# A change to a kernel

A Trainium2 kernel in raw Bass. Each change is traced through the code before it is run; then its result is given, and at the end why.

## The inputs

From the reference program:

~~~python
D_MODEL = 1024
BATCH = 1
SEQ = 256
DEPTH = 2
N_MIXERS = 3
D_FF = 2816
RMS_EPS = 1e-6
S5_WIDTH = D_MODEL
S5_GROUP = 16
S5_GROUPS = S5_WIDTH // S5_GROUP
S5_STATE = 64
S5_CHUNK = 128
S5_DT_MIN = 1e-3
S5_DT_MAX = 1e-1
SB_HEAD_DIM = 64
SB_HEADS = D_MODEL // SB_HEAD_DIM
SB_BLOCK = 128
LRU_WIDTH = D_MODEL
LRU_BLOCK_WIDTH = 256
LRU_BLOCKS = LRU_WIDTH // LRU_BLOCK_WIDTH
LRU_CONV = 4
LRU_C = 8.0
N_S5 = len(range(0, DEPTH, N_MIXERS))
N_SB = len(range(1, DEPTH, N_MIXERS))
N_LRU = len(range(2, DEPTH, N_MIXERS))
kernel_name = "hybrid_s5_stickbreak_rglru_macaron"
~~~

The reference program's inputs, by name, type and shape:

~~~text
x: float32 [1, 256, 1024]
ffn1_norm: float32 [2, 1024]
ffn1_w_in: float32 [2, 1024, 5632]
ffn1_w_out: float32 [2, 2816, 1024]
mix_norm: float32 [2, 1024]
ffn2_norm: float32 [2, 1024]
ffn2_w_in: float32 [2, 1024, 5632]
ffn2_w_out: float32 [2, 2816, 1024]
final_norm: float32 [1024]
s5_w_in: float32 [1, 1024, 1024]
s5_lam_re: float32 [1, 64, 64]
s5_lam_im: float32 [1, 64, 64]
s5_log_dt: float32 [1, 64]
s5_b_re: float32 [1, 64, 64, 16]
s5_b_im: float32 [1, 64, 64, 16]
s5_c_re: float32 [1, 64, 16, 64]
s5_c_im: float32 [1, 64, 16, 64]
s5_d: float32 [1, 1024]
s5_w_out: float32 [1, 1024, 2048]
sb_w_qkv: float32 [1, 1024, 3072]
sb_w_out: float32 [1, 1024, 1024]
lru_w_in: float32 [0, 1024, 2048]
lru_conv_w: float32 [0, 4, 1024]
lru_conv_b: float32 [0, 1024]
lru_w_a: float32 [0, 4, 256, 256]
lru_b_a: float32 [0, 4, 256]
lru_w_x: float32 [0, 4, 256, 256]
lru_b_x: float32 [0, 4, 256]
lru_lambda: float32 [0, 1024]
lru_w_out: float32 [0, 1024, 1024]
~~~

## The kernel

This version passes the check below. Parts that the changes do not touch are left out, as marked.

~~~python
import math
from contextlib import ExitStack
import concourse.bass as bass
from concourse import mybir
F32, F32R, BF16, I32 = mybir.dt.float32, mybir.dt.float32r, mybir.dt.bfloat16, mybir.dt.int32
ALU = mybir.AluOpType
ACT = mybir.ActivationFunctionType
P = 128
SEQ = 256
D = 1024
DF = 2816
KB = D // P
# ... lines 13 to 15 left out
RING = 4
FFN_UNITS = 3 * NF
S5_IN, S5_OUT = KB, 2 * KB
FFN_BASE = [0, FFN_UNITS + S5_IN + S5_OUT]
S5_BASE = FFN_UNITS
# ... lines 21 to 27 left out
assert (NF - 2) % BODY == 0 and (3 * BODY) % RAW == 0 and (3 * BODY) % RING == 0
STEP_ARRAYS, S5_ARRAYS = 4, 5
GROUP, STATE = 16, 64
PAIRS = 32
CH = 2 * GROUP
STEPS = 4
# ... lines 34 to 39 stand in the diff
WARM_UP = 12
ROTATIONS = [(0, 1), (2, 3), (4, 5), (6, 7), (8, 9), (10, 11)]
assert 2 ** len(ROTATIONS) == CHUNKS
HEAD = 64
# ... lines 44 to 50 left out
def trunk(nc, x_in, gains, wstream, lam_re, lam_im, log_dt, b_re, b_im, c_re, c_im, skip, out):
    with ExitStack() as ctx:
        def sb(name, shape, dt=F32):
            return ctx.enter_context(nc.sbuf_tensor(name, shape, dt))
        def sem(name):
            return ctx.enter_context(nc.semaphore(name))
        raw = sb("raw", [P, RAW, D])
        w_hi = sb("w_hi", [P, RING, D], F32R)
        w_lo = sb("w_lo", [P, RING, D], F32R)
        x = sb("x", [P, KB, SEQ])
        g_hi = sb("g_hi", [P, KB, SEQ], F32R)
        g_lo = sb("g_lo", [P, KB, SEQ], F32R)
        h_hi = sb("h_hi", [P, 2, SEQ], F32R)
# ... lines 64 to 69 stand in the diff
        eps = sb("eps", [P, 1])
        ident = sb("ident", [P, P])
        par = sb("par", [P, 20, PAIRS])
        par_i = sb("par_i", [P, PAIRS], I32)
        skip_col = sb("skip_col", [P, BLOCKS])
        with nc.sbuf_tensor("low_part", [P, 4096], F32) as low:
# ... lines 76 to 78 left out
        with nc.sbuf_tensor("s5_memory", [P, 26 * 1024], F32) as arena:
# ... lines 80 to 88 left out
        dense = [arena[:, 4096 + 2048 * k:6144 + 2048 * k].rearrange("p (a j h) -> p a j h", a=PAIRS, j=STEPS)
                 for k in range(2)]
        powers = arena[:, 2048:2560].rearrange("p (w j r a) -> p w j r a", w=2, j=STEPS, r=2)
        pool_par = arena[:, 2560:2816].rearrange("p (k w r a) -> p k w r a", k=2, w=2, r=2)
        skip_diag = ssq[:, 0:BLOCKS * CH].rearrange("p (k c) -> p k c", k=BLOCKS)
        rot = arena[:, 16384:20480].rearrange("p (r a c) -> p r a c", r=2, a=PAIRS)
        rho = arena[:, 20480:22528].rearrange("p (a c) -> p a c", a=PAIRS)
# ... lines 96 to 102 stand in the diff
        az = sb("az", [P, 2, 2, 384])
        ez = sb("ez", [P, 2, 384])
        sp_ = sb("softplus", [P, 2, 384])
        sp_hi = sb("sp_hi", [P, 2, 384], F32R)
        sp_lo = sb("sp_lo", [P, 2, 384], F32R)
        wts = sb("wts", [P, 2, 384])
        neg = sb("neg", [P, 2, P])
# ... lines 110 to 117 left out
        acc = ctx.enter_context(nc.psum_tensor("acc", [P, 4, 512], F32))
        gu = ctx.enter_context(nc.psum_tensor("gu", [P, 2, 512], F32))
        mx = ctx.enter_context(nc.psum_tensor("mx", [P, 2, 512], F32))
        raw_in = [sem(f"raw_in{s}") for s in range(RAW)]
        hi_ready, lo_ready, unit_done = sem("hi_ready"), sem("lo_ready"), sem("unit_done")
        x_loaded = [sem(f"x_loaded{h}") for h in range(KB // 2)]
        first_half = [sem(f"first_half{unit}") for unit in range(2)]
        half_hi, half_lo, ones_ready = sem("half_hi"), sem("half_lo"), sem("ones_ready")
        gain_loaded, s5_loaded, steps_loaded = sem("gain_loaded"), sem("s5_loaded"), sem("steps_loaded")
        x_ready, ghi_ready, g_ready = sem("x_ready"), sem("ghi_ready"), sem("g_ready")
        sq_ready, sq_added = sem("sq_ready"), sem("sq_added")
        sum_ready, rstd_ready = sem("sum_ready"), sem("rstd_ready")
        root_ready = sem("root_ready")
        acc_ready = sem("acc_ready")
        gu_scaled, silu_ready, h_ready = sem("gu_scaled"), sem("silu_ready"), sem("h_ready")
        hhi_ready, hlo_ready = sem("hhi_ready"), sem("hlo_ready")
        const_ready, eps_ready = sem("const_ready"), sem("eps_ready")
        par_ready, par_act, par_dve = sem("par_ready"), sem("par_act"), sem("par_dve")
        powers_ready, dense_ready, padded = sem("powers_ready"), sem("dense_ready"), sem("padded")
# ... lines 137 to 147 stand in the diff
        rcol_done, rcol_ready, v_ready = sem("rcol_done"), sem("rcol_ready"), sem("v_ready")
        att_const, qk_ready, logits_done = sem("att_const"), sem("qk_ready"), sem("logits_done")
        az_ready, ez_ready, ln_ready = sem("az_ready"), sem("ez_ready"), sem("ln_ready")
        sp_ready, arg_done = sem("sp_ready"), sem("arg_done")
        wts_ready, o_done = sem("wts_ready"), sem("o_done")
        dve_step, pool_step = sem("dve_step"), sem("pool_step")
        xg_ready, y_ready, stored = sem("xg_ready"), sem("y_ready"), sem("stored")
        def z_of(q):
            return u[:, QP * q:QP * (q + 1), :].rearrange("p a c -> p (a c)").rearrange(
                "p (j i h) -> p j i h", j=STEPS, i=4)
        def turned_z(q):
# ... lines 159 to 172 stand in the diff
            return dst, src
        def turned_state(k):
            return (state_in[k // 8][:, 4 * (k % 8):4 * (k % 8) + 4, :],
                    mx[:, k % 2, :].rearrange("p (a s) -> p a s", a=4))
        def out_bank(cb):
            return (gu, mx)[cb // 2 % 2][:, cb % 2, 0:SEQ]
# ... lines 179 to 219 left out
        def _(act):
            def split_hi(unit, s_raw, s_ring, known=None):
                act.wait_ge(raw_in[s_raw], 16 * (known if known is not None else unit // RAW + 1))
                if not isinstance(unit, int) or unit >= RING:
                    act.wait_ge(unit_done, unit - RING + 1)
                act.activation(w_hi[:, s_ring, :], raw[:, s_raw, :], ACT.Copy).then_inc(hi_ready, 1)
# ... lines 226 to 232 left out
            def round_h(n, f):
                act.wait_ge(h_ready, NF * n + f + 1)
                act.activation(h_hi[:, f % 2, :], tmp[:, f % 2, 3, :], ACT.Copy).then_inc(hhi_ready, 1)
            def root(n):
                act.wait_ge(sum_ready, n + 1)
                if n == 0:
                    act.wait_ge(eps_ready, 1)
                else:
# ... lines 241 to 246 stand in the diff
                silu(n, 0)
                round_h(n, 0)
                split_after(FFN_BASE[n] + 1)
            def ffn_second(n):
# ... lines 251 to 256 left out
            def ffn_turn(n, i):
                base = FFN_BASE[n]
                for m in range(BODY):
                    g0 = gate_unit(base, 2 + m)
                    f0 = NF * n + 2 + m
                    for k in range(3):
                        if k == 1:
# ... lines 264 to 267 left out
                            act.activation(h_hi[:, m % 2, :], tmp[:, m % 2, 3, :],
                                           ACT.Copy).then_inc(hhi_ready, 1)
# ... lines 270 to 279 left out
            def scaled_block(n, d):
# ... lines 281 to 285 left out
                act.activation(g_hi[:, d, :], x[:, d, :], ACT.Copy,
                               scale=gain[:, n, d:d + 1]).then_inc(ghi_ready, 1)
            def squared_pair(n, p):
                two = x[:, 2 * p:2 * p + 2, :].rearrange("p k t -> p (k t)")
                if p == 0:
                    if n:
                        act.wait_ge(sum_ready, n)
                    dst = ssq[:, :]
                else:
                    if p == 3:
                        act.wait_ge(sq_added, 3 * n + 1)
                    dst = two_squares(p)
                act.activation(dst, two, ACT.Square).then_inc(sq_ready, 1)
# ... lines 299 to 302 left out
            def norm(n):
                for d in range(KB):
                    norm_block(n, d)
# ... lines 306 to 314 left out
            def read_turned(k):
                act.wait_ge(turned, k + 1)
                act.activation(*turned_state(k), ACT.Copy).then_inc(turned_read, 1)
            def read_kernels(half):
                act.wait_ge(zeroed, 1)
                act.wait_ge(kernels_done, half + 1)
                for a in range(2):
                    for j in range(STEPS):
                        last = act.activation(*toep_block(half, a, j), ACT.Copy)
                last.then_inc(toep_act, 1)
# ... lines 325 to 339 left out
                if 8 <= late < 16:
                    read_turned(late + 1)
                split_after(g0 + 2)
# ... lines 343 to 363 stand in the diff
                def gelu(q):
                    act.wait_ge(y_done, q + 1)
                    act.activation(z_of(q), acc[:, q, :].rearrange("p (i j h) -> p j i h", i=4, j=STEPS),
                                   ACT.Gelu_apprx_tanh).then_inc(z_ready, 1)
                def round_z(q):
                    act.wait_ge(z_turned, q + 1)
                    act.activation(m_hi[:, 2 * q:2 * q + 2, :].rearrange("p t (c j) -> p t c j", j=STEPS),
                                   turned_z(q), ACT.Copy).then_inc(m_hi_ready, 2)
# ... lines 372 to 379 left out
                for cb in range(KB):
# ... lines 381 to 383 left out
                    act.wait_ge(unit_done, b + KB + 2 * cb + 2)
# ... lines 385 to 388 left out
            def attention():
# ... lines 390 to 396 left out
                def values(t, half):
                    act.activation(v[:, t, 512 * half:512 * half + 512], acc[:, 2 * t + half, :], ACT.Copy,
                                   scale=r_col[:, t:t + 1]).then_inc(v_ready, 1)
# ... lines 400 to 443 left out
            def last_squares():
                for d in range(KB):
                    act.wait_ge(x_ready, 5 * KB + d + 1)
                    act.activation(squares_out[:, d, :], x[:, d, :], ACT.Square).then_inc(sq_ready, 1)
            act.dma_start(gain[:, :, :], gains).then_inc(gain_loaded, 16)
            for h in range(2):
                half = slice(D // 2 * h, D // 2 * (h + 1))
                for unit in range(2):
                    act.wait_ge(raw_in[unit] if h else first_half[unit], 16)
                    act.activation(w_hi[:, unit, half], raw[:, unit, half],
                                   ACT.Copy).then_inc(hi_ready if h else half_hi, 1)
# ... lines 455 to 460 left out
            squared_pair(0, 3)
# ... lines 462 to 464 left out
            s5_exponentials()
            ffn_first(0, 0)
            s5_angles()
# ... lines 468 to 478 stand in the diff
                ffn_first(n, (2, 3, 5)[n - 1])
                ffn_second(n)
                ffn_loop(n, 0, TURNS - (n == 3))
                if n == 3:
                    ffn_turn(n, TURNS - 1)
                else:
                    norm(n + 2)
# ... lines 486 to 491 left out
        def _(dve):
            count = [0]
            def step(ins):
                count[0] += 1
                ins.then_inc(dve_step, 1)
                dve.wait_ge(dve_step, count[0])
            def split_lo(n):
                dve.wait_ge(hi_ready, n + 1)
                dve.tensor_tensor(w_lo[:, n % RING, :], raw[:, n % RAW, :], w_hi[:, n % RING, :].bitcast(F32),
                                  ALU.subtract).then_inc(lo_ready, 1)
# ... lines 502 to 551 left out
            def root(n):
                dve.wait_ge(root_ready, n + 1)
                dve.reciprocal(rstd[:, :], rstd[:, :]).then_inc(rstd_ready, 1)
                dve.wait_ge(rstd_ready, n + 1)
# ... lines 556 to 566 left out
            def norm(n, layer):
                for bank in range(5):
                    if bank < 4:
                        ffn_update(layer, bank)
                    if bank:
                        dve.wait_ge(x_ready, KB * (n - 1) + 2 * bank)
                        low_part(n, 2 * bank - 2)
                        low_part(n, 2 * bank - 1)
            def s5_product(k):
# ... lines 576 to 578 left out
                each = lambda x_: x_.unsqueeze(2).broadcast_to([P, PAIRS, STEPS, GROUP])
# ... lines 580 to 592 left out
            def s5_rotation(k, r):
                n = 2 ** k
                t = [rot_tmp[:, i, :, 0:n] for i in range(2)]
                re, im = rot[:, 0, :, 0:n], rot[:, 1, :, 0:n]
# ... lines 597 to 604 left out
            def read_kernels(half):
                dve.wait_ge(zeroed, 1)
                dve.wait_ge(kernels_done, half + 1)
                for a in range(2, 4):
                    for j in range(STEPS):
                        last = dve.tensor_copy(*toep_block(half, a, j))
                last.then_inc(toep_dve, 1)
            def prep_turn(f):
# ... lines 613 to 623 left out
                if 0 <= f - FIRST_ROTATED < 4:
                    if f == FIRST_ROTATED:
                        dve.wait_ge(rot_started, 1)
                    s5_rotation(SMALL_ROTATIONS + (f - FIRST_ROTATED) // 2, (f - FIRST_ROTATED) % 2)
                    if f == FIRST_ROTATED + 3:
                        dve.sem_inc(rot_ready, 1)
# ... lines 630 to 675 stand in the diff
                lo, hi = m
                for t in range(2):
                    last = dve.tensor_tensor(lo[:, t], turned_z(q)[:, t], hi[:, t].bitcast(F32), ALU.subtract)
# ... lines 679 to 705 stand in the diff
                s5_low(3)
                for cb in range(KB):
                    split_after(b + KB + 2 * cb)
                    dve.wait_ge(sg_ready, cb + 1)
                    if cb >= 2:
                        dve.wait_ge(x_ready, KB + cb - 1)
                    dve.tensor_tensor(tmp[:, cb % 2, 3, :], gu[:, cb % 2, 0:SEQ], tmp[:, cb % 2, 2, :],
                                      ALU.mult).then_inc(mix_read, 1)
                    dve.wait_ge(mix_read, cb + 1)
                    dve.tensor_tensor(x[:, cb, :], x[:, cb, :], tmp[:, cb % 2, 3, :], ALU.add).then_inc(x_ready, 1)
# ... lines 716 to 719 left out
            def attention():
# ... lines 721 to 727 left out
                dve.tensor_copy(r_col[:, :], mx[:, 0, 0:2]).then_inc(rcol_ready, 1)
                def scale_qk(cb):
                    dve.wait_ge(unit_done, b + KB + 2 * cb + 2)
# ... lines 731 to 764 left out
                for cb in range(KB):
                    dve.wait_ge(unit_done, b + 3 * KB + cb + 1)
                    dve.tensor_tensor(x[:, cb, :], x[:, cb, :], out_bank(cb), ALU.add).then_inc(x_ready, 1)
# ... lines 768 to 772 left out
            dve.memset(eps[:, :], EPS).then_inc(eps_ready, 1)
            for h in range(2):
                half = slice(D // 2 * h, D // 2 * (h + 1))
                for unit in range(2):
                    dve.wait_ge(hi_ready if h else half_hi, unit + 1)
                    dve.tensor_tensor(w_lo[:, unit, half], raw[:, unit, half], w_hi[:, unit, half].bitcast(F32),
                                      ALU.subtract).then_inc(lo_ready if h else half_lo, 1)
# ... lines 780 to 784 left out
            dve.wait_ge(par_ready, 1)
            dve.reciprocal(par[:, 11, :], par[:, 18, :]).then_inc(par_dve, 1)
            ffn_second(0)
            for f in PREP_TURNS:
                prep_turn(f)
            norm(1, 0)
            split_after(FFN_BASE[0] + FFN_UNITS - 2)
            split_after(FFN_BASE[0] + FFN_UNITS - 1)
            s5_mixer()
            for n in (1, 2, 3):
                ffn_first(n, (2, 3, 5)[n - 1])
                ffn_second(n)
                ffn_loop(n, 0, TURNS - (n == 3))
                if n == 3:
                    ffn_turn(n, TURNS - 1)
                else:
                    norm(n + 2, n)
# ... lines 802 to 812 left out
            for d in range(0, KB, 2):
                two = g_out[:, d:d + 2, :]
                dve.tensor_tensor(two, two, rstd[:, :].unsqueeze(1).broadcast_to([P, 2, SEQ]),
                                  ALU.mult).then_inc(y_ready, 1)
        @block.tensor
        def _(pe):
            def three(dst, unit_slot, cols, hi, lo, start, stop, check=False):
                a, b_ = w_hi[:, unit_slot, cols], w_lo[:, unit_slot, cols]
# ... lines 821 to 831 stand in the diff
                        pe.wait_ge(lo_ready, n + 2)
                    pe.wait_ge(ready, first + kb + 1)
                    for r in range(2):
                        mm = three(bank[:, SEQ * r:SEQ * (r + 1)], (n + r) % RING, slice(P * kb, P * kb + P),
                                   hi[:, kb, :], lo[:, kb, :], kb == 0 and r == 0, kb == KB - 1, check=True)
                        if kb == KB - 1:
                            mm.then_inc(unit_done, 1)
            def down_unit(s, m, first=False, last_block=False):
                for d in range(KB):
                    mm = three(acc[:, d // 2, SEQ * (d % 2):SEQ * (d % 2 + 1)], s, slice(P * d, P * d + P),
                               h_hi[:, m, :], h_lo[:, m, :], first and d % 2 == 0, last_block, check=True)
                    if last_block and d % 2 and d < KB - 1:
                        mm.then_inc(acc_ready, 1)
                mm.then_inc(unit_done, 1)
            def squares(n):
                pe.wait_ge(sq_added, 3 * (n + 1))
                pe.matmul(mx[:, 1, 0:SEQ], ones[:, :], ssq[:, 0:SEQ], start=True, stop=False)
                mm = pe.matmul(mx[:, 1, 0:SEQ], ones[:, :], ssq[:, SEQ:2 * SEQ], start=False, stop=True)
                mm.then_inc(sum_ready, 1)
            def ffn_first(n, norm_index):
# ... lines 852 to 860 left out
                else:
                    for pair in range(KB // 2):
                        for r in range(2):
                            pe.wait_ge(lo_ready if pair >= 2 else half_lo, r + 1)
                            for kb in (2 * pair, 2 * pair + 1):
                                pe.wait_ge(g_ready, kb + 1)
                                mm = three(gu[:, 0, SEQ * r:SEQ * (r + 1)], r, slice(P * kb, P * kb + P),
# ... lines 868 to 907 left out
            def turn(k):
# ... lines 909 to 920 left out
                for a in range(4):
                    mm = pe.transpose(mx[:, k % 2, P * a:P * (a + 1)], b_pow[:, k // 8, 4 * (k % 8) + a, :],
                                      ident[:, :])
                mm.then_inc(turned, 1)
            def kernels(half):
# ... lines 926 to 928 left out
                for k in range(4 * half, 4 * half + 4):
# ... lines 930 to 940 left out
                    for a in range(4):
                        mm = pe.matmul(mx[CH * a:CH * (a + 1), half, at:at + CH], ident[:, CH * a:CH * (a + 1)],
                                       skip_diag[:, k, :], start=False, stop=True, skip_group_check=True)
                mm.then_inc(kernels_done, 1)
            def prep_turn(f):
# ... lines 946 to 961 left out
                    turn(late + 1)
                if f == KERNEL_TURN:
                    kernels(1)
# ... lines 965 to 972 stand in the diff
                for a in range(QP):
                    for r in range(2):
# ... lines 975 to 981 stand in the diff
            def y_of(q, a):
# ... lines 983 to 991 stand in the diff
                                       start=False, stop=r == 1, skip_group_check=True)
                mm.then_inc(y_done, 1)
            def s5_turn(q):
                pe.wait_ge(z_ready, q + 1)
                zq = u[:, QP * q:QP * (q + 1), :].rearrange("p a c -> p (a c)")
                for j in range(STEPS):
                    mm = pe.transpose(acc[:, q, P * j:P * (j + 1)], zq[:, P * j:P * (j + 1)], ident[:, :])
                mm.then_inc(z_turned, 1)
            PASSES = ("hi*hi", "hi*lo", "lo*hi")
            def value_gate(cb, kbs, passes, first=False, last=False):
                n = S5_BASE + KB + 2 * cb
                for kb in kbs:
                    pe.wait_ge(m_hi_ready, kb + 1)
                    if "hi*lo" in passes:
                        pe.wait_ge(m_ready, kb + 1)
                    if kb == kbs[0]:
                        pe.wait_ge(lo_ready if "lo*hi" in passes else hi_ready, n + 2)
                    for r in range(2):
                        for p in passes:
                            w_, m_ = (w_lo if p[:2] == "lo" else w_hi), (m_lo if p[3:] == "lo" else m_hi)
                            w = w_[:, (n + r) % RING, P * kb:P * kb + P]
                            mm = pe.matmul(gu[:, cb % 2, SEQ * r:SEQ * (r + 1)], w, m_[:, kb, :],
                                           start=first and kb == kbs[0] and r == 0 and p == passes[0],
                                           stop=last and kb == kbs[-1] and p == passes[-1], skip_group_check=True)
                        if last and kb == kbs[-1]:
# ... lines 1017 to 1039 stand in the diff
                pe.wait_ge(inflow_read, 3)
                early, late = range(4), range(4, KB)
                value_gate(0, early, ("hi*hi", "lo*hi"), first=True)
                value_gate(1, early, ("hi*hi",), first=True)
# ... lines 1044 to 1057 left out
            def output_unit(dst, s):
                for kb in range(KB):
                    mm = three(dst, s, slice(P * kb, P * kb + P), m_hi[:, kb, :], m_lo[:, kb, :],
                               kb == 0, kb == KB - 1)
                mm.then_inc(unit_done, 1)
            def attention():
                b = ATT_BASE
                for kb in range(KB):
# ... lines 1066 to 1068 left out
                    for t in range(2):
                        gh, gl = g_hi[:, kb, P * t:P * (t + 1)], g_lo[:, kb, P * t:P * (t + 1)]
                        for half in range(2):
# ... lines 1072 to 1074 left out
                            dst = acc[:, 2 * t + half, :]
                            pe.matmul(dst, gh, w_hi[:, s, cols], start=kb == 0, stop=False)
                            pe.matmul(dst, gh, w_lo[:, s, cols], start=False, stop=False)
                            mm = pe.matmul(dst, gl, w_hi[:, s, cols], start=False, stop=kb == KB - 1)
# ... lines 1079 to 1082 left out
                for t in range(2):
                    mm = pe.matmul(mx[:, 0, t:t + 1], rstd[0:1, P * t:P * (t + 1)], ones[0:1, 0:1],
                                   start=True, stop=True)
                mm.then_inc(rcol_done, 1)
                def project(cb, r):
                    n = b + KB + 2 * cb + r
                    pe.wait_ge(lo_ready, n + 1)
                    if cb >= 2:
                        pe.wait_ge(qk_ready, cb - 1)
                    column_unit(gu[:, cb % 2, SEQ * r:SEQ * (r + 1)], n % RING)
# ... lines 1093 to 1204 left out
        def _(pool):
            count = [0]
            def step(ins):
                count[0] += 1
                ins.then_inc(pool_step, 1)
                pool.wait_ge(pool_step, count[0])
            def norm(n):
                for p in range(1, KB // 2):
                    pool.wait_ge(sq_ready, 4 * n + p + 1)
                    if p > 1:
                        pool.wait_ge(sq_added, 3 * n + p - 1)
                    pool.tensor_tensor(ssq[:, :], ssq[:, :], two_squares(p), ALU.add).then_inc(sq_added, 1)
# ... lines 1217 to 1238 left out
            def s5_powers():
# ... lines 1240 to 1263 left out
                for k in range(STEPS - 1):
                    src, dst = both(k), both(k + 1)
# ... lines 1266 to 1270 left out
            def s5_angle_powers():
# ... lines 1272 to 1275 left out
                src = (12, 13)
                for dst in [(12, 13)] + ROTATIONS:
# ... lines 1278 to 1281 left out
                    src = dst
            def s5_skip():
                pool.wait_ge(s5_loaded, 16 * S5_ARRAYS)
                pool.wait_ge(sum_ready, 1)
                for a in range(4):
                    rows = slice(CH * a, CH * (a + 1))
# ... lines 1288 to 1294 left out
            def s5_pad(i):
                pool.wait_ge(dense_ready, i + 1)
                dst = (b_pow, state_out)[i // 2].rearrange("p r a (j c) -> p r a j c", j=STEPS)
                for g2 in range(2):
                    rows, cols = slice(STATE * g2, STATE * (g2 + 1)), slice(GROUP * g2, GROUP * (g2 + 1))
                    pool.tensor_copy(dst[rows, i % 2, :, :, cols], dense[i % 2][rows]).then_inc(padded, 1)
                    pool.wait_ge(padded, 2 * i + g2 + 1)
            def s5_tables():
# ... lines 1303 to 1306 left out
                for k in range(SMALL_ROTATIONS):
                    n = 2 ** k
                    t = [rot_tmp[:, r, :, 0:n] for r in range(2)]
                    re, im = rot[:, 0, :, 0:n], rot[:, 1, :, 0:n]
# ... lines 1311 to 1313 left out
                    step(pool.tensor_tensor(rot[:, 0, :, n:2 * n], t[0], t[1], ALU.subtract))
                    step(pool.tensor_tensor(t[0], im, l_re, ALU.mult))
                    step(pool.tensor_tensor(t[1], re, l_im, ALU.mult))
                    step(pool.tensor_tensor(rot[:, 1, :, n:2 * n], t[0], t[1], ALU.add))
                pool.sem_inc(rot_started, 1)
                pool.wait_ge(turned, 16)
# ... lines 1320 to 1338 stand in the diff
                step(pool.memset(big[:, :], 0.0))
                step(pool.affine_select(out=neg[:, 0, :], in_=neg[:, 1, :], compare_op=ALU.is_ge, fill=0.0, base=0,
                                        pattern=[[-1, P]], channel_multiplier=1))
                step(pool.tensor_copy(neg_r[:, :, :], neg[:, :, :]))
# ... lines 1343 to 1349 left out
            pool.sem_inc(const_ready, 1)
# ... lines 1351 to 1359 left out
            for i in range(1, 4):
                s5_pad(i)
            pool.memset(toep, 0.0).then_inc(zeroed, 1)
# ... lines 1363 to 1373 stand in the diff
                norm(n)
def lay_out(a):
    import numpy as np
    stream = np.empty((UNITS, P, D), np.float32)
# ... lines 1378 to 1428 left out
def kernel(**inputs):
# ... lines 1430 to 1434 left out
    for name, a in lay_out({k: np.asarray(v) for k, v in inputs.items()}).items():
        a = np.ascontiguousarray(a)
        arrays[f"{name}_dram"] = a
        args.append(nc.dram_tensor(f"{name}_dram", a.shape, mybir.dt.from_np(a.dtype), kind="ExternalInput").ap())
# ... lines 1439 to 1442 left out
~~~

## The check

Each version is built for the chip and then run in the instruction-level simulator with its race detector on. The run must end, and the outputs must be finite and agree with the reference within bounds. A version can fail by a data race, a semaphore race, a deadlock, NaN or inf, wrong values, a read of memory that it has not written, or a refusal by the build. The simulator fills memory that was never written with NaN and refuses most reads of bytes that still belong to an earlier tile.

## Change 1, to the kernel above

~~~diff
--- before.py
+++ after.py
@@ -34,6 +34,7 @@
 CHUNKS = SEQ // STEPS
 QUARTERS = 4
 QP = PAIRS // QUARTERS
+PAIR_ORDER = (0, 4, 1, 5, 2, 6, 3, 7)
 BLOCKS = PAIRS // 4
 FIRST_PRODUCT, FIRST_TURNED, KERNEL_TURN, LATE_TURNED, FIRST_ROTATED = 3, 7, 12, 15, 17
 SMALL_ROTATIONS = 4
@@ -64,6 +65,7 @@
         h_lo = sb("h_lo", [P, 2, SEQ], F32R)
         tmp = sb("tmp", [P, 2, 4, SEQ])
         rstd = sb("rstd", [P, SEQ])
+        rstd_step = sb("rstd_step", [P, CHUNKS])
         ssq = sb("ssq", [P, 2 * SEQ])
         gain = sb("gain", [P, 7, KB])
         ones = sb("ones", [P, P])
@@ -96,7 +98,7 @@
         u = arena[:, 22528:24576].rearrange("p (a c) -> p a c", a=PAIRS)
         rot_tmp = arena[:, 24576:26624].rearrange("p (r a c) -> p r a c", r=2, a=PAIRS)
         state_im = arena[:, 24576:25600].rearrange("p (k a c) -> p k a c", k=2, a=QP)
-        pool_tmp = arena[:, 25600:26624].rearrange("p (k a c) -> p k a c", k=2, a=QP)
+        own_u = arena[:, 25600:26624].rearrange("p (k t n) -> p k t n", k=2, t=2)
         mod = tmp[:, :, :, :].rearrange("p a b t -> p (a b t)").rearrange("p (k n) -> p k n", k=4)
         v = sb("v", [P, 2, D])
         qk = sb("qk", [P, 2, 2, SEQ])
@@ -137,11 +139,11 @@
         turned, turned_read, kernels_done = sem("turned"), sem("turned_read"), sem("kernels_done")
         toep_act, toep_dve = sem("toep_act"), sem("toep_dve")
         rot_started, rot_ready = sem("rot_started"), sem("rot_ready")
-        u_scaled, turned_back = sem("u_scaled"), sem("turned_back")
+        u_copied, u_moved, turned_back = sem("u_copied"), sem("u_moved"), sem("turned_back")
+        rotated, unrotated, state_cleared = sem("rotated"), sem("unrotated"), sem("state_cleared")
         zeroed, skip_ready, own_done = sem("zeroed"), sem("skip_ready"), sem("own_done")
         u_ready, inflow_done, inflow_read = sem("u_ready"), sem("inflow_done"), sem("inflow_read")
-        v_scanned, scan_read = sem("v_scanned"), sem("scan_read")
-        real_ready, imag_ready = sem("real_ready"), sem("imag_ready")
+        v_scanned, state_ready = sem("v_scanned"), sem("state_ready")
         y_done, z_ready, z_turned = sem("y_done"), sem("z_ready"), sem("z_turned")
         m_hi_ready, m_ready = sem("m_hi_ready"), sem("m_ready")
         sg_ready, mix_read = sem("sg_ready"), sem("mix_read")
@@ -159,14 +161,6 @@
             return acc[:, q, :].rearrange("p (j t c) -> p t c j", j=STEPS, t=2)
         def two_squares(p):
             return tmp[:, p % 2, 0:2, :].rearrange("p k t -> p (k t)")
-        scaled_u = ssq[:, :].rearrange("p (t n) -> p t n", t=2)
-        def copy_u(copy, q, js):
-            for j in js:
-                for i in range(4):
-                    src = scaled_u[CH * i:CH * (i + 1)].rearrange("p t (c j) -> p t c j", j=STEPS)[:, :, :, j]
-                    last = copy(u[CH * j:CH * (j + 1), QP * q:QP * (q + 1), :].rearrange(
-                        "p (t i) c -> p t i c", t=2)[:, :, i, :], src)
-            return last
         def toep_block(half, a, j):
             src = mx[CH * a:CH * (a + 1), half, :].rearrange("p (k s) -> p k s", k=4)[:, :, 0:P - CH * j]
             dst = toep.rearrange("p (k a) s -> p k a s", a=4)[CH * j:CH * (j + 1), 4 * half:4 * half + 4, a, CH * j:P]
@@ -241,6 +235,14 @@
                     act.wait_ge(rstd_ready, n)
                 act.activation(rstd[:, :], mx[:, 1, 0:SEQ], ACT.Sqrt, scale=1.0 / D,
                                bias=eps[:, :]).then_inc(root_ready, 1)
+            def root_by_steps(n):
+                act.wait_ge(sum_ready, n + 1)
+                for j in range(STEPS):
+                    rows = slice(CH * j, CH * (j + 1))
+                    last = act.activation(rstd_step[rows, :],
+                                          mx[rows, 1, 0:SEQ].rearrange("p (c j) -> p c j", j=STEPS)[:, :, j],
+                                          ACT.Sqrt, scale=1.0 / D, bias=eps[rows, :])
+                last.then_inc(root_ready, 1)
             def ffn_first(n, norm_index):
                 root(norm_index)
                 split_after(FFN_BASE[n])
@@ -343,21 +345,23 @@
             def s5_mixer():
                 b = S5_BASE
                 def inputs(q):
-                    act.wait_ge(u_scaled, q + 1)
-                    copy = lambda dst, src: act.activation(dst, src, ACT.Copy)
-                    if q:
-                        copy_u(copy, q, (0, 1)).then_inc(u_ready, 1)
-                    copy_u(copy, q, (2, 3)).then_inc(u_ready, 1)
+                    act.wait_ge(unit_done, b + 2 * q + 2)
+                    if q == 0:
+                        act.wait_ge(rot_ready, 1)
+                    if q >= 2:
+                        act.wait_ge(u_moved, q - 1)
+                    act.activation(own_u[:, q % 2], acc[:, q, :].rearrange("p (t n) -> p t n", t=2),
+                                   ACT.Copy).then_inc(u_copied, 1)
+                inputs(0)
+                root_by_steps(1)
                 split_after(b)
                 split_after(b + 1)
-                root(1)
                 split_after(b + 2)
-                inputs(0)
+                inputs(1)
                 split_after(b + 3)
                 split_after(b + 4)
+                inputs(2)
                 split_after(b + 5)
-                inputs(1)
-                inputs(2)
                 split_after(b + 6)
                 inputs(3)
                 split_after(b + 7)
@@ -468,11 +472,11 @@
             ffn_second(0)
             for f in PREP_TURNS:
                 prep_turn(f)
+            act.preload_act_table(ACT.Sqrt)
             for d in range(KB):
                 scaled_block(1, d)
-            for d in range(KB):
-                if d % 2:
-                    squared_pair(1, d // 2)
+            for p in range(KB // 2):
+                squared_pair(1, p)
             split_after(FFN_BASE[0] + FFN_UNITS - 1)
             s5_mixer()
             for n in (1, 2, 3):
@@ -630,46 +634,58 @@
                 hidden_high(f % 2, f + 1)
                 split_after(g0 + 1)
                 hidden_low(f % 2, f + 1)
+            def add_squares(n):
+                for p in range(1, KB // 2):
+                    dve.wait_ge(sq_ready, 4 * n + p + 1)
+                    if p > 1:
+                        dve.wait_ge(sq_added, 3 * n + p - 1)
+                    dve.tensor_tensor(ssq[:, :], ssq[:, :], two_squares(p), ALU.add).then_inc(sq_added, 1)
+            def root_by_steps(n):
+                dve.wait_ge(root_ready, n + 1)
+                dve.reciprocal(rstd_step[:, :], rstd_step[:, :]).then_inc(rstd_ready, 1)
+                dve.wait_ge(rstd_ready, n + 1)
             def s5_scale_u(q):
-                dve.wait_ge(unit_done, S5_BASE + 2 * q + 2)
-                if q:
-                    dve.wait_ge(u_ready, 2 * q)
-                dve.tensor_tensor(scaled_u, acc[:, q, :].rearrange("p (t n) -> p t n", t=2),
-                                  rstd[:, :].unsqueeze(1).broadcast_to([P, 2, SEQ]), ALU.mult).then_inc(u_scaled, 1)
-                if q == 0:
-                    dve.wait_ge(u_scaled, 1)
-                    copy_u(dve.tensor_copy, 0, (0, 1)).then_inc(u_ready, 1)
+                dve.wait_ge(u_moved, q + 1)
+                dve.tensor_tensor(u[:, QP * q:QP * (q + 1), :], acc[:, q, :].rearrange("p (a c) -> p a c", a=QP),
+                                  rstd_step[:, :].unsqueeze(1).broadcast_to([P, QP, CHUNKS]),
+                                  ALU.mult).then_inc(u_ready, 1)
+            def tables(q):
+                both = rot[:, :, QP * q:QP * (q + 1), :].rearrange("p r a c -> p r (a c)")
+                return both, both[:, 0, :], both[:, 1, :]
             def s5_scan(q):
                 dve.wait_ge(inflow_done, q + 1)
-                if q:
-                    dve.wait_ge(scan_read, q)
-                    dve.wait_ge(real_ready, q)
-                else:
+                if q == 0:
                     dve.wait_ge(hlo_ready, NF)
-                re, im = ((gu, mx)[q % 2][:, r, :] for r in range(2))
-                cos, sin = (rot[:, r, QP * q:QP * (q + 1), :].rearrange("p a c -> p (a c)") for r in range(2))
+                flow = (gu, mx)[q % 2]
+                both, cos, sin = tables(q)
                 decay = rho[:, QP * q:QP * (q + 1), :].rearrange("p a c -> p (a c)")
-                dve.tensor_tensor(mod[:, 0, :], re, cos, ALU.mult)
-                step(dve.tensor_tensor(mod[:, 1, :], im, sin, ALU.mult))
+                dve.tensor_tensor(mod[:, 0:2, :], flow[:, :, :], both, ALU.mult).then_inc(rotated, 1)
+                dve.tensor_tensor(mod[:, 2, :], flow[:, 0, :], sin, ALU.mult)
+                dve.tensor_tensor(mod[:, 3, :], flow[:, 1, :], cos, ALU.mult).then_inc(inflow_read, 1)
+                dve.wait_ge(rotated, q + 1)
                 dve.tensor_tensor(mod[:, 0, :], mod[:, 0, :], mod[:, 1, :], ALU.add).then_inc(turned_back, 1)
-                dve.tensor_tensor(mod[:, 2, :], im, cos, ALU.mult)
-                dve.wait_ge(turned_back, 2 * q + 1)
-                dve.tensor_tensor_scan(mod[:, 1, :], decay, mod[:, 0, :], 0.0, ALU.mult, ALU.add).then_inc(v_scanned, 1)
-                step(dve.tensor_tensor(mod[:, 3, :], re, sin, ALU.mult))
-                dve.sem_inc(inflow_read, 1)
-                dve.tensor_tensor(mod[:, 2, :], mod[:, 2, :], mod[:, 3, :], ALU.subtract).then_inc(turned_back, 1)
-                dve.wait_ge(turned_back, 2 * q + 2)
-                dve.tensor_tensor_scan(mod[:, 3, :], decay, mod[:, 2, :], 0.0, ALU.mult, ALU.add).then_inc(v_scanned, 1)
-            def s5_real(q):
+                dve.wait_ge(inflow_read, q + 1)
+                dve.tensor_tensor(mod[:, 1, :], mod[:, 3, :], mod[:, 2, :], ALU.subtract).then_inc(turned_back, 1)
+                for r in range(2):
+                    dve.wait_ge(turned_back, 2 * q + r + 1)
+                    dve.tensor_tensor_scan(mod[:, 2 + r, :], decay, mod[:, r, :], 0.0, ALU.mult,
+                                           ALU.add).then_inc(v_scanned, 1)
+            def s5_state(q):
+                both, cos, sin = tables(q)
+                real = u[:, QP * q:QP * (q + 1), :]
+                each = lambda k: mod[:, k, :].rearrange("p (a c) -> p a c", a=QP)[:, :, 0:CHUNKS - 1]
                 dve.wait_ge(v_scanned, 2 * q + 2)
-                real = u[:, QP * q:QP * (q + 1), :]
+                dve.tensor_tensor(mod[:, 0:2, :], mod[:, 2:4, :], both, ALU.mult).then_inc(unrotated, 1)
+                dve.tensor_tensor(mod[:, 2, :], mod[:, 2, :], sin, ALU.mult)
+                dve.tensor_tensor(mod[:, 3, :], mod[:, 3, :], cos, ALU.mult).then_inc(unrotated, 1)
                 dve.wait_ge(own_done, q + 1)
                 dve.memset(real[:, :, 0:1], 0.0)
-                cos, sin = (rot[:, r, QP * q:QP * (q + 1), :].rearrange("p a c -> p (a c)") for r in range(2))
-                dve.tensor_tensor(mod[:, 0, :], mod[:, 1, :], cos, ALU.mult)
-                step(dve.tensor_tensor(mod[:, 2, :], mod[:, 3, :], sin, ALU.mult))
-                a_, b_ = (mod[:, k, :].rearrange("p (a c) -> p a c", a=QP)[:, :, 0:CHUNKS - 1] for k in (0, 2))
-                dve.tensor_tensor(real[:, :, 1:CHUNKS], a_, b_, ALU.subtract).then_inc(real_ready, 1)
+                dve.wait_ge(unrotated, 2 * q + 1)
+                dve.tensor_tensor(real[:, :, 1:CHUNKS], each(0), each(1), ALU.subtract)
+                dve.wait_ge(unrotated, 2 * q + 2)
+                if q >= 2:
+                    dve.wait_ge(y_done, q - 1)
+                dve.tensor_tensor(state_im[:, q % 2, :, 1:CHUNKS], each(2), each(3), ALU.add).then_inc(state_ready, 1)
             def s5_low(q):
                 dve.wait_ge(m_hi_ready, 2 * q + 2)
                 m = (t[:, 2 * q:2 * q + 2, :].rearrange("p t (c j) -> p t c j", j=STEPS) for t in (m_lo, m_hi))
@@ -679,27 +695,28 @@
                 last.then_inc(m_ready, 2)
             def s5_mixer():
                 b = S5_BASE
+                add_squares(1)
+                root_by_steps(1)
+                s5_scale_u(0)
                 split_after(b)
                 split_after(b + 1)
-                root(1)
+                s5_scan(0)
+                s5_scale_u(1)
+                s5_state(0)
                 split_after(b + 2)
-                s5_scale_u(0)
                 split_after(b + 3)
-                s5_scale_u(1)
+                s5_scan(1)
+                s5_scale_u(2)
+                s5_state(1)
                 split_after(b + 4)
                 split_after(b + 5)
-                s5_scale_u(2)
-                s5_scan(0)
-                s5_real(0)
-                s5_scan(1)
+                s5_scan(2)
                 s5_scale_u(3)
-                s5_real(1)
-                s5_scan(2)
-                s5_real(2)
+                s5_state(2)
                 s5_scan(3)
                 s5_low(0)
                 s5_low(1)
-                s5_real(3)
+                s5_state(3)
                 split_after(b + 6)
                 split_after(b + 7)
                 s5_low(2)
@@ -821,11 +838,12 @@
                 pe.matmul(dst, a, hi, start=start, stop=False, skip_group_check=check)
                 pe.matmul(dst, a, lo, start=False, stop=False, skip_group_check=check)
                 return pe.matmul(dst, b_, hi, start=False, stop=stop, skip_group_check=check)
-            def column_unit(dst, s):
-                for kb in range(KB):
+            def column_unit(dst, s, kbs=range(KB)):
+                for kb in kbs:
                     last = three(dst, s, slice(P * kb, P * kb + P), g_hi[:, kb, :], g_lo[:, kb, :],
                                  kb == 0, kb == KB - 1)
-                last.then_inc(unit_done, 1)
+                if kbs[-1] == KB - 1:
+                    last.then_inc(unit_done, 1)
             def two_units(bank, n, ready, first, hi, lo, kbs=range(KB)):
                 for kb in kbs:
                     if kb == 0:
@@ -965,8 +983,16 @@
                 pe.wait_ge(lo_ready, g0 + 3)
                 pe.wait_ge(hlo_ready, f)
                 down_unit((g0 + 2) % RING, (f + 1) % 2)
+            def s5_move(q):
+                pe.wait_ge(u_copied, q + 1)
+                for i in range(4):
+                    for j in range(STEPS):
+                        dst = acc[CH * j:CH * (j + 1), q, :].rearrange("p (t i c) -> p t i c", t=2, i=4)[:, :, i, :]
+                        src = own_u[:, q % 2].rearrange("p t (c j) -> p t c j", j=STEPS)[:, :, :, j]
+                        mm = pe.matmul(dst, ident[:, CH * i:CH * (i + 1)], src, start=True, stop=True)
+                mm.then_inc(u_moved, 1)
             def s5_inflow(q):
-                pe.wait_ge(u_ready, 2 * q + 2)
+                pe.wait_ge(u_ready, q + 1)
                 if q >= 2:
                     pe.wait_ge(inflow_read, q - 1)
                 bank = (gu, mx)[q % 2]
@@ -975,7 +1001,8 @@
                         mm = pe.matmul(bank[:, r, CHUNKS * a:CHUNKS * (a + 1)], state_in[r][:, QP * q + a, :],
                                        u[:, QP * q + a, :], start=True, stop=True)
                 mm.then_inc(inflow_done, 1)
-                for a in range(QP):
+            def s5_own(q):
+                for a in PAIR_ORDER:
                     mm = pe.matmul(y_of(q, a), u[:, QP * q + a, :], toep[:, QP * q + a, :],
                                    start=a % 4 == 0, stop=False, skip_group_check=True)
                 mm.then_inc(own_done, 1)
@@ -983,9 +1010,10 @@
                 rows = slice(CHUNKS * (a // 4), CHUNKS * (a // 4 + 1))
                 return acc[rows, q, P * (a % 4):P * (a % 4 + 1)]
             def s5_outflow(q):
-                pe.wait_ge(real_ready, q + 1)
-                pe.wait_ge(imag_ready, q + 1)
-                for a in range(QP):
+                pe.wait_ge(state_ready, q + 1)
+                if q == 0:
+                    pe.wait_ge(state_cleared, 1)
+                for a in PAIR_ORDER:
                     for r in range(2):
                         state = (u[:, QP * q + a, :], state_im[:, q % 2, a, :])[r]
                         mm = pe.matmul(y_of(q, a), state, state_out[:, r, QP * q + a, :],
@@ -1017,23 +1045,32 @@
                             mm.then_inc(unit_done, 1)
             def s5_mixer():
                 b = S5_BASE
-                def project(k):
+                def project(k, kbs=range(KB)):
                     pe.wait_ge(lo_ready, b + k + 1)
-                    column_unit(acc[:, k // 2, SEQ * (k % 2):SEQ * (k % 2 + 1)], (b + k) % RING)
+                    column_unit(acc[:, k // 2, SEQ * (k % 2):SEQ * (k % 2 + 1)], (b + k) % RING, kbs)
                 two_units(acc[:, 0, :], b, g_ready, KB, g_hi, g_lo)
-                project(2)
                 squares(1)
+                project(2, range(0, 4))
+                s5_move(0)
+                project(2, range(4, KB))
+                s5_inflow(0)
                 project(3)
+                s5_own(0)
+                s5_move(1)
                 project(4)
+                s5_inflow(1)
                 project(5)
+                s5_own(1)
+                s5_outflow(0)
+                s5_move(2)
                 project(6)
-                s5_inflow(0)
-                s5_inflow(1)
+                s5_inflow(2)
                 project(7)
-                s5_outflow(0)
-                s5_inflow(2)
+                s5_own(2)
                 s5_outflow(1)
+                s5_move(3)
                 s5_inflow(3)
+                s5_own(3)
                 s5_turn(0)
                 s5_turn(1)
                 s5_outflow(2)
@@ -1320,19 +1357,6 @@
                 step(pool.tensor_scalar(rho, par[:, 19, :].unsqueeze(2).broadcast_to([P, PAIRS, CHUNKS]), 1.0, None,
                                         ALU.mult))
                 step(pool.memset(rho[:, :, 0:1], 0.0))
-            def s5_imaginary(q):
-                cos, sin = (rot[:, r, QP * q:QP * (q + 1), :] for r in range(2))
-                vr, vi = (mod[:, k, :].rearrange("p (a c) -> p a c", a=QP) for k in (1, 3))
-                pool.wait_ge(v_scanned, 2 * q + 1)
-                pool.tensor_tensor(pool_tmp[:, 0], vr, sin, ALU.mult)
-                pool.wait_ge(v_scanned, 2 * q + 2)
-                step(pool.tensor_tensor(pool_tmp[:, 1], vi, cos, ALU.mult))
-                pool.sem_inc(scan_read, 1)
-                if q >= 2:
-                    pool.wait_ge(y_done, q - 1)
-                pool.tensor_tensor(state_im[:, q % 2, :, 1:CHUNKS], pool_tmp[:, 0, :, 0:CHUNKS - 1],
-                                   pool_tmp[:, 1, :, 0:CHUNKS - 1], ALU.add).then_inc(imag_ready, 1)
-                pool.wait_ge(imag_ready, q + 1)
             def attention_masks():
                 pool.wait_ge(x_ready, 2 * KB)
                 step(pool.memset(neg[:, 1, :], -1.0))
@@ -1363,11 +1387,8 @@
             s5_angle_powers()
             pool.wait_ge(zeroed, 1)
             s5_tables()
-            norm(1)
             pool.wait_ge(rot_ready, 1)
-            step(pool.memset(state_im[:, :, :, 0:1], 0.0))
-            for q in range(QUARTERS):
-                s5_imaginary(q)
+            pool.memset(state_im[:, :, :, 0:1], 0.0).then_inc(state_cleared, 1)
             norm(2)
             attention_masks()
             for n in (3, 4, 5):
~~~

### Trace

1. Hunks in order.
 - `PAIR_ORDER` is a new pair order.
 - `rstd_step` is [P, 64] fp32, 256 bytes per partition.
 - `own_u` takes arena columns 25600:26624 and replaces `pool_tmp`. It overlaps `rot_tmp`.
 - Semaphores removed: `u_scaled`, `scan_read`, `real_ready`, `imag_ready`. Added: `u_copied`, `u_moved`, `rotated`, `unrotated`, `state_cleared`, `state_ready`.
 - `copy_u` is gone. ScalarE gets `root_by_steps`, a new `inputs(q)` and a Sqrt table preload.
 - VectorE takes over the norm-1 square sums and the imaginary state, with new `s5_scan` and `s5_state`.
 - TensorE gets `s5_move`, a split `column_unit`, a separate `s5_own` and a new issue order.
 - Pool loses `norm(1)` and `s5_imaginary`. It only clears column 0 of `state_im`.

2. Shapes of the move. `dst` is `acc[CH*j:CH*(j+1), q, :]` viewed as (t i c) at fixed i, giving [32, 2, 64]. `src` is `own_u[:, q % 2]` as (c j) at fixed j, giving [128, 2, 64]. The stationary `ident[:, CH*i:CH*(i+1)]` picks rows 32i to 32i+31. This is the mapping of the removed `copy_u`: row block j, pair 4t+i, chunk c. The outputs start at partitions 0, 32, 64 and 96, which are legal column tiles. Each matmul has start and stop set and accumulates nothing, so clearing bits in its quadrant of the bank harms nothing. Closed.

3. Scaling by steps. `rstd_step[rows]` holds the root for token 4c+j on row block j, which is the layout now in `acc`. `root_ready` rises once at the last of four activations, to 2; VectorE waits for `n + 1` = 2 and raises `rstd_ready` to 2. A later `root(2)` waits for `rstd_ready` 2. Counts agree.

4. Square sums for n = 1. VectorE waits for `sq_ready` 6, 7 and 8, and for `sq_added` 4 at p=2 and 5 at p=3. `squared_pair(1, 3)` waits for `sq_added` 4, raised by the p=1 add. TensorE waits for 6. Pool's first three increments lie behind `sum_ready` 1, which `squared_pair(1, 0)` awaits; Pool's next ones wait for `sq_ready` 10. Increments from two engines are therefore ordered. No semaphore race here.

5. Can the new order deadlock?
 - `split_hi(unit)` waits for `unit_done` at unit-RING+1, so units b to b+3 need no mixer split if `split_after(n)` prepares unit n+4. Its body is left out.
 - ScalarE: `inputs(0)` needs `unit_done` b+2, from `two_units`. `squares(1)` needs VectorE's adds, which need only earlier ScalarE squares.
 - TensorE: `s5_move(0)` needs `u_copied` 1, and `s5_inflow(0)` needs `u_ready` 1, raised before VectorE's first mixer split. `s5_move(1)` follows `project(3)`, so `inputs(1)` has its `unit_done` b+4.
 - Middle: `s5_move(2)` needs `inputs(2)`, which needs `unit_done` b+6 from `project(5)` and `u_moved` 1. `s5_inflow(2)` needs `u_ready` 3 after `s5_scan(1)`, whose `inflow_done` 2 is already raised.
 - Last: `inputs(3)` needs b+8 and `u_moved` 2; `s5_inflow(3)` needs `u_ready` 4 after `s5_scan(2)`, with `inflow_done` 3 raised.
 No cycle appears.

6. PSUM banks. ScalarE reads acc bank q after both of its units. TensorE writes it again only after `u_copied`. VectorE reads it after `u_moved`, and `s5_own(q)` follows an inflow that waited for `u_ready`. Work between move and inflow goes to other banks: `project(2, range(4, KB))` to bank 1, `project(4)` to 2, `project(6)` to 3. In `s5_own`, pairs 0 and 4 start the two 64-row halves before other columns of those halves, so accumulation bits are right; nothing starts again in bank q before `s5_outflow(q)`. The `mx` bank read by `root_by_steps` is reused by `s5_inflow(1)`, behind `u_ready` 2. Closed.

7. Algebra of scan and state. `mod[0:2]` = re·cos, im·sin; `mod[2]` = re·sin; `mod[3]` = im·cos. The sum and the difference match the old ones. The state products are vr·cos, vi·sin, vr·sin and vi·cos, combined as real minus and imaginary plus, as before. Reads after writes are guarded by `rotated`, `inflow_read`, `turned_back`, `v_scanned` and `unrotated` at q+1, q+1, 2q+r+1, 2q+2 and 2q+1 / 2q+2.

8. Is overwriting `mod` behind a VectorE read safe? `mod[:, 1, :]` is rewritten after the add reads it, and `s5_scan(1)` rewrites slots last read by `s5_state(0)`, without the old `real_ready` wait. The Trainium skill calls the VectorE queue strict FIFO and says that the next op normally does not start before the pipe empties; its warning about missing waits concerns a read after a write. These are writes after reads on one engine, so they look safe, though some risk of a report stays.

9. `own_u` over `rot_tmp`: Pool's use precedes `rot_started`, VectorE waits for that and raises `rot_ready`, and ScalarE waits `act.wait_ge(rot_ready, 1)` before `inputs(0)`. Closed, subject to rotation lines left out. The cleared column of `state_im` is covered by `state_cleared` before `s5_outflow(0)`.

10. Which ordering left with the Pool blocks? `s5_tables` does `pool.sem_inc(rot_started, 1)`, then `pool.wait_ge(turned, 16)`, and only afterwards writes `step(pool.tensor_scalar(rho, ...))` and `step(pool.memset(rho[:, :, 0:1], 0.0))`. VectorE reads these bytes as `decay = rho[:, QP*q:QP*(q+1), :]` in `tensor_tensor_scan`. What makes that read wait for Pool?
 - Before: Pool's `norm(1)` followed `rho` and raised `sq_added` to 6. TensorE's `squares(1)`, then `sum_ready`, `root_ready`, `u_scaled` and `inflow_done`, carried that to the scan.
 - After: `sq_added` 4 to 6 come from VectorE itself.

11. Remaining edges into `s5_scan(0)`:
 - `inflow_done` 1 comes from TensorE after `u_ready` 1; behind that stand `u_moved`, `u_copied`, `rot_ready` and the norm chain.
 - `rot_ready` comes from VectorE, which waited only for `rot_started`, raised before `rho`.
 - `hlo_ready` belongs to the FFN; `rotated`, `inflow_read` and `turned_back` are VectorE's own.
 - `pool_step` is waited on by Pool in the printed lines.
 - `state_cleared` does follow `rho`, but its only printed wait is in `s5_outflow(0)`, which TensorE issues after `s5_inflow(0)` and `s5_inflow(1)`. It can order `s5_scan(2)`, not scans 0 and 1.
 The suspicion holds: VectorE's reads of pairs 0 to 15 of `rho` and Pool's writes have no happens-before edge. Pool may well finish early in time, but the engines synchronize only through semaphores, and a race detector asks for that edge.

12. Weighing. Shapes, bank use, counts and algebra close. The removed `norm(1)` was also the only visible signal ahead of `s5_scan(0)` that `rho` was written, and its replacement reaches TensorE too late for the first two scans. The unordered access exists on every schedule, while values would probably still come out right. The forecast is a data race on `rho` between Pool and VectorE, first at `s5_scan(0)`. The guardless overwrites of `mod` are a weaker second candidate of the same class.

Verdict before the run: it fails with a data race (chance of passing: 10 in 100).

### Result

The version deadlocked.

~~~text
DeadlockException: Deadlock detected!
simulate(): machine quiescent with 44 timeline(s) still parked — deadlock:
  core 0 I-1842: parked on SemWait { wait: SyncWait { sync_type: semaphore, id: 103, ant_name: Some("hi_ready"), wait_mode: sem_ge_imm, wait_value: Some(70), wait_reg: None }, receive_overhead_ns: 7 }
  core 0 I-4836: parked on SemWait { wait: SyncWait { sync_type: semaphore, id: 122, ant_name: Some("sq_added"), wait_mode: sem_ge_imm, wait_value: Some(6), wait_reg: None }, receive_overhead_ns: 29 }
~~~

## Trying a fix

The message parks one instruction at `hi_ready` 70 and another at `sq_added` 6. The latter is TensorE's `squares(1)`. Likely `split_after(n)` prepares unit n+4, so `hi_ready` 70 is VectorE's split of unit 69 in `split_after(FFN_BASE[0] + FFN_UNITS - 1)`. ScalarE supplies it only after `squared_pair(1, 3)`, which waits for `sq_added` 4. The change moved that increment to VectorE's `add_squares(1)`, inside `s5_mixer`, behind that very split: a cycle. Step 5 missed it. The adds must precede the split; moving them retains VectorE ownership and ScalarE's order. Step 11's separate missing edge on `rho` is mended too: `s5_scan(0)` must wait for `state_cleared`, which Pool raises after its `rho` steps.

~~~diff
--- before.py
+++ after.py
@@ -656,4 +656,5 @@
                 dve.wait_ge(inflow_done, q + 1)
                 if q == 0:
+                    dve.wait_ge(state_cleared, 1)
                     dve.wait_ge(hlo_ready, NF)
                 flow = (gu, mx)[q % 2]
@@ -696,5 +697,4 @@
             def s5_mixer():
                 b = S5_BASE
-                add_squares(1)
                 root_by_steps(1)
                 s5_scale_u(0)
@@ -807,4 +807,5 @@
             norm(1, 0)
             split_after(FFN_BASE[0] + FFN_UNITS - 2)
+            add_squares(1)
             split_after(FFN_BASE[0] + FFN_UNITS - 1)
             s5_mixer()
~~~

ScalarE's squares now receive `sq_added` 4 before VectorE needs `hi_ready` 70, and TensorE receives 6. No count changes. Pool reaches `state_cleared` after `turned` 16 and `rot_ready`, both raised by the preparation turns, so the added wait should close no cycle and orders all `rho` reads. The remaining risk is a hidden fault, such as unguarded overwrites of `mod` or a dependence in left-out lines; passing is more likely than not. Chance of passing: 77 in 100.

The patched version failed with a data race.

~~~text
RaceCondition: Single-core race (core 0)
WRITE(tmp) without proper synchronization with prior op READ(tmp) which is DVE instruction #213, but this WRITE is only synchronized with DVE instructions through #212.
Prior Instruction I-1867 : DVE TensorTensor wait:S[rotated]>=1 out=[dt.float32@tmp_set:[[2048, 128], [1, 512]]] in=[dt.float32@tmp_set:[[2048, 128], [1, 512]], dt.float32@tmp_set+512:[[2048, 128], [1, 512]]] op=AluOpType.add  update:S[turned_back]++1
Current Instruction I-1869 : DVE TensorTensor wait:S[inflow_read]>=1 out=[dt.float32@tmp_set+512:[[2048, 128], [1, 512]]] in=[dt.float32@tmp_set+1536:[[2048, 128], [1, 512]], dt.float32@tmp_set+1024:[[2048, 128], [1, 512]]] op=AluOpType.subtract  update:S[turned_back]++1
~~~

### A second try, on top of the first

The first cause was right: the deadlock is gone, and a race it hid shows. I-1867, the add raising `turned_back`, reads `tmp_set+512`, slot 1 of `mod`; I-1869, the subtract, writes slot 1 after waiting only for `inflow_read` 1. This is step 8's candidate: queue order does not satisfy the check for a write after a read. Recounting every slot gives three more: the first scan writes slot 2, which the subtract reads; the two in-place products in `s5_state` write slots 2 and 3, which the wide product reads; and `s5_scan(q + 1)` rewrites slots read by the last two operations of `s5_state(q)`. The repair supplies `turned_back` 2q+1, `turned_back` 2q+2, `unrotated` 2q+1 and, for q above 0, `state_ready` q, each just before its first overwrite.

~~~diff
--- before.py
+++ after.py
@@ -658,4 +658,6 @@
                     dve.wait_ge(state_cleared, 1)
                     dve.wait_ge(hlo_ready, NF)
+                else:
+                    dve.wait_ge(state_ready, q)
                 flow = (gu, mx)[q % 2]
                 both, cos, sin = tables(q)
@@ -667,7 +669,8 @@
                 dve.tensor_tensor(mod[:, 0, :], mod[:, 0, :], mod[:, 1, :], ALU.add).then_inc(turned_back, 1)
                 dve.wait_ge(inflow_read, q + 1)
+                dve.wait_ge(turned_back, 2 * q + 1)
                 dve.tensor_tensor(mod[:, 1, :], mod[:, 3, :], mod[:, 2, :], ALU.subtract).then_inc(turned_back, 1)
                 for r in range(2):
-                    dve.wait_ge(turned_back, 2 * q + r + 1)
+                    dve.wait_ge(turned_back, 2 * q + 2)
                     dve.tensor_tensor_scan(mod[:, 2 + r, :], decay, mod[:, r, :], 0.0, ALU.mult,
                                            ALU.add).then_inc(v_scanned, 1)
@@ -678,4 +681,5 @@
                 dve.wait_ge(v_scanned, 2 * q + 2)
                 dve.tensor_tensor(mod[:, 0:2, :], mod[:, 2:4, :], both, ALU.mult).then_inc(unrotated, 1)
+                dve.wait_ge(unrotated, 2 * q + 1)
                 dve.tensor_tensor(mod[:, 2, :], mod[:, 2, :], sin, ALU.mult)
                 dve.tensor_tensor(mod[:, 3, :], mod[:, 3, :], cos, ALU.mult).then_inc(unrotated, 1)
~~~

Every overwrite of a `mod` slot now waits for its last reader. Each new wait names an increment issued earlier in VectorE's own queue, and `state_ready` q comes from `s5_state(q - 1)`, printed before `s5_scan(q)`, so no cycle arises and no count changes. The increment on a later operation also covers the unmarked one before it. What remains is a further fault in code not yet reached, such as a bank or arena hand-over resting on left-out lines; passing is likely. Chance of passing: 80 in 100.

The patched version passed the check.

The run confirms that the slot waits end the race on `mod` and that the moved adds end the deadlock; the patched version was not run on a chip. It removes both reported faults, but no run shows that a chip would meet the race on `mod`, where one engine overwrites a slot behind its own earlier read. No run tested `state_cleared` or any one slot wait alone. The four-unit lead of `split_after` is inferred, since its body is left out; it agrees with `hi_ready` 70 in the message.

## Why change 1 failed

The rule of the deadlock comes from the code: each engine passes its waits in its own order. Before the change Pool's `norm(1)` made the sums, outside the cycle between ScalarE and VectorE. Such a cycle would hang a chip too (not run); the Trainium skill names unsatisfiable semaphore waits as a cause of hangs.

The rule of the race comes from the checker's message: an overwrite on the same engine, VectorE here, also needs a wait or an explicit drain that covers the earlier read. In the kernel before the change, the waits for `turned_back` 2q+1 and `real_ready` q stood ahead of overwrites of `mod`.

The trace in hindsight. Step 5 went wrong. It says of VectorE's adds that they "need only earlier ScalarE squares", and starts with the mixer. It never set the queues side by side just before it: ScalarE `squared_pair(1, p)` then `split_after`, VectorE `split_after` then `s5_mixer`. Step 4 had already found the wait of pair 3, and step 5 had used the four-unit lead.

The gap of steps 10 and 11 in the ordering of `rho` is real in the printed lines, but the failing version stops before any `s5_scan`, so step 12 ranked it wrongly. No run shows what the checker says of it, since the first try already held the wait for `state_cleared`.

Step 8 named the very overwrite of `mod[:, 1, :]` that the second message reports, then called it likely safe from the queue's order. Step 7 counted only reads after writes; the same slot-by-slot count for writes after reads would have shown it.

To carry over. When work moves onto another engine, write that engine's queue and those of the engines that wait for the work in order around the call site, and check that no wait ahead of the moved work needs, directly or through another engine, an increment queued behind a wait for that work. Where the rewritten code reuses scratch slots, list the last reader of each slot and the wait that covers it before the next write, on the same engine too.
